# A change to a kernel

A Trainium2 kernel in raw Bass. Each change is traced through the code before it is run; then its result is given, and at the end why.

## The inputs

From the reference program:

~~~python
D_MODEL = 1024
BATCH = 1
SEQ = 256
DEPTH = 2
N_A_LAYERS = DEPTH // 2
N_B_LAYERS = DEPTH - N_A_LAYERS
MLSTM_HEADS = 4
MLSTM_INNER = 2 * D_MODEL
MLSTM_HEAD_DIM = MLSTM_INNER // MLSTM_HEADS
CONV_WIDTH = 4
MLSTM_CHUNK = 128
ATTN_HEADS = 16
ATTN_HEAD_DIM = D_MODEL // ATTN_HEADS
MOBA_BLOCK = 256
MOBA_TOPK = 3
MOBA_QCHUNK = 32
N_EXPERTS = 16
N_GROUPS = 4
EXPERTS_PER_GROUP = N_EXPERTS // N_GROUPS
MOE_TOPK = 2
D_FF_EXPERT = 512
MOE_ROW_BLOCK = 256
DEEPNORM_ALPHA = (2.0 * DEPTH) ** 0.25
DEEPNORM_BETA = (8.0 * DEPTH) ** -0.25
LN_EPS = 1e-5
N_MOD_PER_LAYER = 6
DEPTH_2 = 4
CHUNK = 64
N_MIXERS = 3
EPS = 1e-6
POOL_WINDOWS = (2, 4, 8, 16)
N_POOL_GROUPS = len(POOL_WINDOWS)
POOL_GROUP = D_MODEL // N_POOL_GROUPS
SB_HEAD_DIM = 64
SB_HEADS = D_MODEL // SB_HEAD_DIM
Q_BLOCK = 128
S5_GROUP = 16
S5_GROUPS = D_MODEL // S5_GROUP
S5_STATE = 64
S5_DT_MIN = 1e-3
S5_DT_MAX = 1e-1
MEM_LEN = 256
XA_HEADS = 4
XA_HEAD_DIM = D_MODEL // XA_HEADS
CONV_WIDTH_2 = 3
def setup_inputs(seed=0):
    out = dict(first_inputs(seed))
    for name, value in second_inputs(seed + 1).items():
        if name != "x":
            out[name + "_2"] = value
    return out
def setup_inputs(seed=0):
    import zlib
    import numpy as np
    out = dict(_drawn_inputs(seed))
    spreads = {}
    factors = {'a_gn_g': 8.0,
     'a_skip': 8.0,
     'pool_scale_2': 2.833,
     's5_a_re_2': 64.0,
     's5_a_im_2': 38.192,
     's5_log_dt_2': 38.888,
     's5_b_re_2': 53.048,
     's5_b_im_2': 53.584,
     's5_c_re_2': 54.856,
     's5_c_im_2': 53.768,
     'xa_norm_g_2': 8.0,
     'mem_norm_g_2': 8.0,
     'ffn_conv_b_2': 5.161,
     'final_norm_g_2': 7.629}
    for name, (base, spread) in spreads.items():
        noise = np.random.default_rng([zlib.crc32(name.encode()), seed]).standard_normal(out[name].shape)
        drawn = base * np.exp(spread * noise) if base else spread * noise
        out[name] = __import__('jax').numpy.asarray(drawn.astype(out[name].dtype))
    for name, factor in factors.items():
        out[name] = (out[name] * factor).astype(out[name].dtype)
    return out
~~~

## The kernel

This version passes the check below. Parts that the changes do not touch are left out, as marked.

~~~python
from contextlib import ExitStack
import numpy as np
import concourse.bass as bass
from concourse import mybir
F32 = mybir.dt.float32
F32R = mybir.dt.float32r
ALU = mybir.AluOpType
ACT = mybir.ActivationFunctionType
AX = mybir.AxisListType
P = 128
T = 256
TT = T // P
D = 1024
KD = D // P
# ... lines 15 to 18 left out
MH = 4
MI = 2 * D
MD = MI // MH
NM = MI // P
AH = 16
AD = D // AH
NE = 16
# ... lines 26 to 31 stand in the diff
SP = 64
SC = D // SG
NT5 = SG // 2
G5 = 4
NS5 = 32
XH = 4
XD = D // XH
# ... lines 39 to 41 left out
NSPLIT = 3
NARENA = 17000
SLOT = 2048
NB = 4
# ... lines 46 to 53 left out
NCOLS = 0
for _name, _n in COLS:
# ... lines 56 to 62 stand in the diff
    CONST_AT[_name] = NCONST
    NCONST += _n
ADA_REST = [(v, h) for v in (3, 4, 5, 6, 7, 12, 13, 8, 9, 10, 11) for h in range(4)]
def constants():
    out = np.zeros((P, NCONST), np.float32)
    i, j = np.arange(P)[:, None], np.arange(T)[None, :]
    def put(name, v):
        out[:, CONST_AT[name]:CONST_AT[name] + v.shape[1]] = v
# ... lines 71 to 77 left out
    put("past0", np.where(i < j, 1.0, 0.0))
    put("past1", np.where(i < j[:, :P], 1.0, 0.0))
    cnt = np.stack([1.0 / np.minimum(np.arange(1, T + 1), w) for w in WINDOWS]).reshape(1, -1)
# ... lines 81 to 86 stand in the diff
        self.sem, self.old, self.new, self.n = sem, old, new, 0
    def up(self, *name):
        self.n += 1
        if name:
            self.new[name] = self.n
        return 1
    def named(self, *name):
        self.new[name] = self.n
    def at(self, *name):
        return 1 if self.old is None else self.old[name]
class Waits:
    def __init__(self, eng):
        self.eng, self.met = eng, {}
    def wait_ge(self, sem, value):
        if value > 0 and self.met.get(id(sem), 0) < value:
            self.met[id(sem)] = value
            self.eng.wait_ge(sem, value)
class Book:
    def __init__(self):
        self.counts, self.units, self.unit_at, self.bank = {}, [], {}, {}
class Split:
    def __init__(self, hi, lo):
        self.hi, self.lo = hi, lo
    def __getitem__(self, key):
        return Split(self.hi[key], self.lo[key])
class Views:
    pass
def cols_of(w, c0, n):
    return w[:, c0:c0 + n].rearrange("(k p) n -> p k n", p=P)
def rows_of(w, k0, nk):
    return w[k0 * P:(k0 + nk) * P, :].rearrange("(k p) n -> p k n", p=P)
def row(v):
    return v.rearrange("(a n) -> a n", a=1).broadcast_to([P, v.shape[0]])
def build(nc, A, out, old):
    new = Book()
    ctx = ExitStack()
    with ctx:
        def sb(name, shape):
            return ctx.enter_context(nc.sbuf_tensor(name, shape, F32))
        def sem(name):
            return ctx.enter_context(nc.semaphore(name))
        def count(name):
            return Count(sem(name), None if old is None else old.counts[name], new.counts.setdefault(name, {}))
        ring = [sb(f"ring{i}", [P, SLOT]) for i in range(NSLOT)]
        parts, parts32 = [], []
        for i in range(NSPLIT):
            with nc.sbuf_tensor(f"parts{i}", [P, 2, SLOT], F32R) as part:
# ... lines 134 to 141 left out
        MOD = sb("MOD", [P, 112])
        WR = sb("WR", [P, KD, NE])
        BR = sb("BR", [P, NE])
# ... lines 145 to 150 stand in the diff
        ARENA = sb("ARENA", [P, NARENA])
        RT = sb("RT", [P, D])
        GATE = SHARED[:, :].rearrange("p (g n) -> p g n", g=4)
        MEMN = SHARED[:, 0:2048].rearrange("p (k t) -> p k t", k=KD)
        banks = [ctx.enter_context(nc.psum_tensor(f"bank{i}", [P, 512], F32)) for i in range(8)]
        sums = count("sums_done")
# ... lines 157 to 159 left out
        hi = count("high_parts_done")
        lo = count("low_parts_done")
# ... lines 162 to 168 left out
        def bank2(b):
            return banks[b][:, :].rearrange("p (a t) -> p a t", a=2)
        def const(name, n=None):
            a = CONST_AT[name]
            return CONST[:, a:a + (n or dict(CONSTS)[name])]
# ... lines 174 to 176 left out
        ident = const("ident")
        def bank_of(*key):
            return 4 if old is None else old.bank[key]
        units = [] if old is None else old.units
# ... lines 181 to 185 left out
        for layer in range(DEPTH2):
# ... lines 187 to 195 left out
        class Arena:
# ... lines 197 to 210 left out
            def take2(self, *shape, at=None):
                n = int(np.prod(shape))
                return Split(self.take(*shape, at=at, whole=ARENA_R),
                             self.take(*shape, at=None if at is None else at + n, whole=ARENA_R))
        def mlstm_tiles():
# ... lines 216 to 222 left out
            v.E, v.S, v.ST = a.take(3 * P), a.take(3 * P), a.take(3 * P)
            v.m, v.bn = a.take(16), a.take(TT * 6)
# ... lines 225 to 239 stand in the diff
            v.HT, v.KVH = a.take2(KD, T), a.take2(KD, T)
            v.q, v.k, v.v = a.take(KD, T), a.take(KD, T), a.take(TT, D)
            v.o = a.take2(KD, T, at=2 * KD * T)
# ... lines 243 to 303 left out
        ML, MO, MB, PO = mlstm_tiles(), moe_tiles(), moba_tiles(), pool_tiles()
        ST, XA, FN, S5 = stick_tiles(), cross_tiles(), ffn_tiles(), s5_tiles()
        def powers_steps(C, S, w, n, top):
            while n < top:
                shape = [P, C.shape[1], n]
                cn, sn = (v[:, :, n - 1:n].broadcast_to(shape) for v in (C, S))
                low, high = slice(0, n), slice(n, 2 * n)
# ... lines 311 to 320 left out
            return (m // 2) % 2 == 0
        block = ctx.enter_context(nc.Block())
# ... lines 323 to 330 stand in the diff
                    if before["m"] is None:
                        sp.wait_ge(sums.sem, before["taken"])
                    elif before["m"] % 3 == 2:
                        sp.wait_ge(plo.sem, low_value(before["m"]))
                    else:
                        sp.wait_ge(lo.sem, low_value(before["m"]))
                dst = ring[n % NSLOT][:, 0:size].rearrange("p (k n) -> p k n", k=k)
                eng.dma_start(dst, src).then_inc(slot_landed[n % NSLOT], 16)
# ... lines 339 to 353 stand in the diff
                    pe.wait_ge(slot_landed[n % NSLOT], 16 * (n // NSLOT + 1))
                    return ring[n % NSLOT][:, 0:size].rearrange("p (k n) -> p k n", k=k)
                if m % 3 == 2:
                    pe.wait_ge(plo.sem, low_value(m))
                else:
                    pe.wait_ge(lo.sem, low_value(m))
                return Split(*(parts[m % NSPLIT][:, i, 0:size].rearrange("p (k n) -> p k n", k=k) for i in range(2)))
# ... lines 361 to 368 stand in the diff
            def next_bank(*key):
# ... lines 370 to 376 stand in the diff
                    eng.matmul(o, l.hi, r.lo, start=False, stop=False)
                    return eng.matmul(o, l.lo, r.hi, start=False, stop=stop)
                return eng.matmul(o, l, r, start=start, stop=stop)
            def transposes(b, pairs, *key):
                for at, src in pairs:
                    m, w = src.shape[0], src.shape[1]
                    last = eng.transpose(banks[b][0:w, at:at + m], src, ident[0:m, 0:m])
                last.then_inc(sums.sem, sums.up(*key))
            def to_channels(w, src, nk, n_out, counter, *key):
                for n in range(0, n_out, 2):
                    b = next_bank(*key, n)
                    for j in range(2):
                        for k in range(nk):
                            last = mm(bank2(b)[:, j, :], w[:, k, (n + j) * P:(n + j + 1) * P], src[:, k, :],
                                      k == 0, k == nk - 1)
                    last.then_inc(sums.sem, sums.up(*key, n))
                    frees(b, counter, *key, n)
                taken()
            def to_tokens(w, src, nk, first, end, k0, *key):
                for t in range(TT):
                    for h in range(2):
# ... lines 398 to 400 left out
                        for k in range(nk):
                            last = mm(banks[b][:, :], src[:, k0 + k, t * P:(t + 1) * P],
                                      w[:, k, h * 512:(h + 1) * 512], first and k == 0, end and k == nk - 1)
                        if end:
                            last.then_inc(sums.sem, sums.up(*key, b))
                        else:
                            last.then_inc(sums.sem, sums.up())
# ... lines 408 to 415 left out
            def ada_step(v, h):
# ... lines 417 to 422 left out
                last.then_inc(sums.sem, sums.up("ada", v, h))
                frees(b, vector, "ada", v, h)
                taken()
            def ada_more(n=1):
                for _ in range(n):
                    if ada_rest:
                        ada_step(*ada_rest.pop(0))
# ... lines 430 to 487 left out
            def mlstm():
# ... lines 489 to 505 left out
                last.then_inc(sums.sem, sums.up("gates"))
                frees(b, vector, "gates")
                pe.wait_ge(vector.sem, vector.at("gates"))
                pe.wait_ge(landed["ident"], 16)
# ... lines 510 to 521 left out
                for h in range(MH):
# ... lines 523 to 534 left out
                    last.then_inc(sums.sem, sums.up("qk", h))
# ... lines 536 to 538 left out
                    pe.wait_ge(vector.sem, vector.at("weights", h))
# ... lines 540 to 542 left out
                    pe.wait_ge(scalar.sem, scalar.at("turned", h))
# ... lines 544 to 546 left out
                    for t in range(TT):
                        b = next_bank("hh", h, t)
                        for k in range(t + 1):
                            blk = (0, 1)[t] if k == 0 else 2
                            last = mm(banks[b][:, :], ML.ST[:, blk * P:(blk + 1) * P],
                                      v[:, (0, 1)[t] if k == 0 else 0, :], k == 0, k == t)
                        last.then_inc(sums.sem, sums.up("hh", h, t))
# ... lines 554 to 564 left out
                for s in range(8):
                    w = take(("mlstm_out", s), rows_of(A["a_w_out"], 2 * s, 2), False)
                    to_tokens(w, ML.xc, 2, s == 0, s == 7, 2 * s, "mlstm_out")
# ... lines 568 to 575 stand in the diff
                b = next_bank(*key, "router")
                for t in range(TT):
                    for k in range(KD):
                        last = mm(banks[b][:, t * NE:(t + 1) * NE], MO.H[:, k, t * P:(t + 1) * P], WR[:, k, :],
# ... lines 580 to 615 stand in the diff
                ada_more(4)
                channels(X, vector, "moba")
# ... lines 618 to 640 left out
                def values(g):
# ... lines 642 to 645 left out
                    last.then_inc(sums.sem, sums.up("moba_o", g))
# ... lines 647 to 660 left out
            def early_keys(layer, which):
                pe.wait_ge(vector.sem, vector.at("memory_parts", layer))
# ... lines 663 to 665 left out
            def pool_mixer(layer):
# ... lines 667 to 672 left out
                for t in range(TT):
                    for g in range(4):
# ... lines 675 to 680 left out
                        if g % 2:
                            last.then_inc(sums.sem, sums.up("pool", layer, b))
# ... lines 683 to 809 left out
                    pe.wait_ge(vector.sem, vector.at("memory_parts", layer))
# ... lines 811 to 853 left out
                def up(s):
                    w = take(("ffn_g", layer, s), cols_of(w_up, FF + s * 256, 256))
                    to_channels(w, FN.HT, KD, 2, vector, "ffn_g", layer, s)
                    w = take(("ffn_u", layer, s), cols_of(w_up, s * 256, 256))
                    to_channels(w, FN.HT, KD, 2, vector, "ffn_u", layer, s)
                def down(s):
                    w = take(("ffn_d", layer, s), rows_of(w_dn, 2 * s, 2))
                    pe.wait_ge(vector.sem, vector.at("ffn_hid", layer, s))
                    to_tokens(w, FN.hids[(s // 2) % 3], 2, s == 0, s == KF // 2 - 1, 2 * (s % 2), "ffn_y", layer)
                    sums.named("ffn_down", layer, s)
# ... lines 864 to 887 left out
        def _(eng):
# ... lines 889 to 903 left out
            def low_part(n):
# ... lines 905 to 907 left out
                gp.wait_ge(hi.sem, m + 1)
                eng.tensor_tensor(p[:, 1, 0:size], w, p[:, 0, 0:size].bitcast(F32), ALU.subtract) \
                    .then_inc(plo.sem, 1)
            def ada_more(n=1):
                for _ in range(n):
                    if ada_rest:
                        low_ahead(("ada", *ada_rest.pop(0)))
# ... lines 915 to 943 left out
            def moe(layer):
                key = ("moe", layer)
                ada_more(4)
                load_norm(layer, 1, "ln%d" % (2 * layer), "done")
# ... lines 948 to 965 stand in the diff
            def values(*key, halves=range(2)):
                for s in halves:
# ... lines 968 to 989 left out
            def recurrence(layer):
# ... lines 991 to 998 left out
                def make_table(g):
                    gp.wait_ge(scalar.sem, scalar.at("s5_start", g))
                    C, S = S5.tables[g % 2]
# ... lines 1002 to 1061 left out
        def _(eng):
# ... lines 1063 to 1090 left out
                    sc.wait_ge(sums.sem, before["taken"])
                eng.copy(p[:, 0, 0:size], w).then_inc(hi.sem, 1)
            def order():
                sc.wait_ge(scalar.sem, scalar.n - lag[0])
            def act(o, i, f, *name, bias=0.0, scale=1.0, acc=None):
                order()
                eng.activation(o, i, f, bias=bias, scale=scale, accum_out=acc).then_inc(scalar.sem, scalar.up(*name))
            def copy(o, i, *name):
                order()
                eng.copy(o, i).then_inc(scalar.sem, scalar.up(*name))
# ... lines 1101 to 1103 left out
            def ada_more(n=1):
                for _ in range(n):
                    if ada_rest:
                        high_ahead(("ada", *ada_rest.pop(0)))
# ... lines 1108 to 1119 left out
            def split_high(dst, src, *name, scale=1.0):
                act(dst.hi, src, ACT.Identity, *name, scale=scale)
# ... lines 1122 to 1160 left out
            def mlstm():
# ... lines 1162 to 1175 left out
                for h in range(MH):
                    ada_more(3)
                    E = ML.E
# ... lines 1179 to 1187 left out
                    sc.wait_ge(sums.sem, sums.at("turned", h))
# ... lines 1189 to 1202 left out
                scalar.named("end", "mlstm")
            def moe(layer):
# ... lines 1205 to 1243 stand in the diff
                            for k in range(0, KD, 4):
# ... lines 1245 to 1256 stand in the diff
                fence("moe", 0)
                ada_more(4)
                for t in range(TT):
                    for k in range(0, KD, 4):
                        ks, cs = slice(k, k + 4), slice(t * P, (t + 1) * P)
                        sc.wait_ge(vector.sem, vector.at("moba", "modulated", t, k))
# ... lines 1263 to 1302 left out
            def memory_parts(layer):
                sc.wait_ge(scalar.sem, scalar.n)
                for k in range(KD):
                    split_high(XA.MG[:, k, :], MEMN[:, k, :], "memory_high", layer, k,
                               scale=col("mem_norm_g_2", 8 * layer + k))
# ... lines 1308 to 1362 left out
            def s5(layer):
# ... lines 1364 to 1380 left out
                def start_table(g):
# ... lines 1382 to 1385 left out
                    C, S = S5.tables[g % 2]
# ... lines 1387 to 1510 left out
        def _(eng):
# ... lines 1512 to 1534 left out
            def order():
                ve.wait_ge(vector.sem, vector.n - lag[0])
            def copy(o, i, *name):
                order()
                eng.tensor_copy(o, i).then_inc(vector.sem, vector.up(*name))
            def tt(o, a, b, op, *name):
                order()
                eng.tensor_tensor(o, a, b, op).then_inc(vector.sem, vector.up(*name))
            def ts(o, a, s1, s2, op0, op1, *name):
                order()
                if s2 is None:
                    eng.tensor_scalar(o, a, s1, None, op0).then_inc(vector.sem, vector.up(*name))
                else:
                    eng.tensor_scalar(o, a, s1, s2, op0, op1).then_inc(vector.sem, vector.up(*name))
# ... lines 1549 to 1555 left out
            def reduce(o, i, op, *name, negate=False):
                order()
                if negate:
                    eng.tensor_reduce(o, i, AX.X, op, negate=True).then_inc(vector.sem, vector.up(*name))
                else:
                    eng.tensor_reduce(o, i, AX.X, op).then_inc(vector.sem, vector.up(*name))
# ... lines 1562 to 1588 left out
            def ada_more(n=1):
                for _ in range(n):
                    if ada_rest:
                        ada_step(*ada_rest.pop(0))
            def split_low(dst, src, scale, *name):
                stt(dst.lo, src, scale, dst.hi.bitcast(F32), ALU.mult, ALU.subtract, *name)
# ... lines 1595 to 1678 left out
            def mlstm():
# ... lines 1680 to 1727 left out
                for h in range(MH):
                    ada_more(3)
                    bg, bs = bank_of("gate_rows", h), bank_of("qk", h)
                    E, S = ML.E, ML.S
# ... lines 1732 to 1782 left out
            def moe(layer):
                key = ("moe", layer)
                v = 6 * layer + 3
                fence(*(("mlstm",) if layer == 0 else ("moba",)))
# ... lines 1787 to 1801 stand in the diff
                ve.wait_ge(sums.sem, sums.at(*key, "router"))
                reduce(c2[:, 0:2], L, ALU.max)
                tt(pr, L, wide(c2[:, 0:2]), ALU.subtract, *key, "router")
                vector.named(*key, "logits")
                ve.wait_ge(scalar.sem, scalar.at(*key, "exp"))
# ... lines 1807 to 1826 left out
                ts(w1g, gmw, NEG, -NEG, ALU.mult, ALU.add)
                tt(sel, sel, w1, ALU.add)
# ... lines 1829 to 1869 stand in the diff
            def moba():
                fence("moe", 0)
                ada_more(4)
                for t in range(TT):
                    for k in range(0, KD, 4):
                        ks, cs = slice(k, k + 4), slice(t * P, (t + 1) * P)
                        ve.wait_ge(sums.sem, sums.at("moba", t, k))
                        modulated(t, k, 7, 6, MB.tmp, "moba")("moba", "modulated", t, k)
                        ve.wait_ge(scalar.sem, scalar.at("moba", "high", t, k))
# ... lines 1879 to 2007 left out
            def s5(layer):
# ... lines 2009 to 2067 left out
                V, PR = S5.V, S5.PR
# ... lines 2069 to 2252 left out
    _, names = program(None)
    nc, _ = program(names)
    r = run_bass_kernel_spmd(nc, [arrays], core_ids=[0])
    return r.results[0]["out_0"].reshape(1, T, D)
~~~

## The check

Each version is built for the chip and then run in the instruction-level simulator with its race detector on. The run must end, and the outputs must be finite and agree with the reference within bounds. A version can fail by a data race, a semaphore race, a deadlock, NaN or inf, wrong values, a read of memory that it has not written, or a refusal by the build. The simulator fills memory that was never written with NaN and refuses most reads of bytes that still belong to an earlier tile.

## Change 1, to the kernel above

~~~diff
--- before.py
+++ after.py
@@ -26,6 +26,7 @@
 NG = 4
 EG = NE // NG
 FE = 512
+NU = NE + 3
 DEPTH2 = 4
 WINDOWS = (2, 4, 8, 16)
 SG = 64
@@ -56,7 +57,8 @@
     COL_AT[_name] = NCOLS
     NCOLS += _n
 CONSTS = [("ident", 128), ("dist0", 128), ("dist1", 256), ("causal", 128), ("later", 128), ("negone", 128),
-          ("ones", 128), ("past0", 256), ("past1", 128), ("count", 4 * T), ("prio16", 16), ("prio4", 4)]
+          ("ones", 128), ("past0", 256), ("past1", 128), ("count", 4 * T), ("prio16", 16), ("prio4", 4),
+          ("place", 128), ("slot", 1)]
 CONST_AT = {}
 NCONST = 0
 for _name, _n in CONSTS:
@@ -81,6 +83,8 @@
     put("count", np.broadcast_to(cnt, (P, 4 * T)))
     put("prio16", np.broadcast_to(np.arange(16, 0, -1.0), (P, 16)))
     put("prio4", np.broadcast_to(np.arange(4, 0, -1.0), (P, 4)))
+    put("place", np.broadcast_to(np.arange(1, P + 1.0), (P, P)))
+    put("slot", i + 1.0)
     return out
 class Count:
     def __init__(self, sem, old, new):
@@ -145,6 +149,7 @@
         WIF = sb("WIF", [P, NM, 2 * MH])
         CSIL = sb("CSIL", [P, KD])
         STAT = sb("STAT", [P, 64])
+        BUSY = ctx.enter_context(nc.sbuf_tensor("BUSY", [P, 4], mybir.dt.int32))
         SCR = sb("SCR", [P, P])
         with nc.sbuf_tensor("ARENA_R", [P, NARENA], F32R) as ARENA_R:
             pass
@@ -225,15 +230,25 @@
             return v
         def moe_tiles():
             v, a = Views(), Arena()
-            v.H, v.HT = a.take(KD, T), a.take2(KD, T)
-            v.pr, v.sel, v.w1, v.w2, v.comb = (a.take(TT, NE) for _ in range(5))
+            x = a.take(3, 2 * KD * P, whole=ARENA_R)
+            v.XS = [Split(*(x[:, n, i * KD * P:(i + 1) * KD * P].rearrange("p (k s) -> p k s", k=KD)
+                            for i in range(2))) for n in range(3)]
+            v.XB = [x[:, n, :].rearrange("p (i k s) -> p i k s", i=2, k=KD) for n in range(3)]
+            v.mem = a.take(TT, D, at=2 * 2 * KD * P)
+            v.HR = a.take2(TT, D)
+            v.SIL = [a.take(FE) for _ in range(2)]
+            v.HID = a.take2(4, P)
+            v.H = a.take(KD, T, at=a.at)
+            v.Y = a.take2(D)
+            v.S = a.take(TT, 2 * P, whole=ARENA_R)
+            v.ST = [a.take(T, whole=ARENA_R) for _ in range(4)]
+            v.pr, v.sel, v.w1, v.w2 = (a.take(TT, NE) for _ in range(4))
+            v.place, v.comb = a.take(TT, NU), a.take(TT, NU)
+            v.weight = a.take(4)
             v.c2 = a.take(4)
             v.pairs, v.gs, v.gm = a.take(TT * NG, 6), a.take(TT, NG), a.take(TT, NG)
-            v.HID = [a.take2(4, T) for _ in range(2)]
-            v.CB = [a.take(T) for _ in range(2)]
-            v.SGT = [a.take(2, T) for _ in range(2)]
-            v.PR = [a.take(2, T) for _ in range(2)]
-            v.mem = a.take(TT, D)
+            v.load, v.top = a.take(NE), a.take(8)
+            v.most, v.pick, v.busy = a.take(3, NE), a.take(3, NE), a.take(4)
             return v
         def moba_tiles():
             v, a = Views(), Arena()
@@ -323,8 +338,15 @@
         @block.sync
         def _(eng):
             sp = Waits(eng)
+            busiest = {}
             for n, u in enumerate(units):
                 src = u["src"]
+                if u["spill"]:
+                    layer, o = u["spill"]
+                    if (layer, o) not in busiest:
+                        sp.wait_ge(vector.sem, vector.at("moe", layer, "busiest"))
+                        busiest[layer, o] = eng.value_load(BUSY[0:1, o:o + 1], min_val=0, max_val=NE - 1)
+                    src = u["pick"](busiest[layer, o])
                 k, size = src.shape[1], src.shape[1] * src.shape[2]
                 if n >= NSLOT:
                     before = units[n - NSLOT]
@@ -339,15 +361,15 @@
         @block.tensor
         def _(eng):
             pe = Waits(eng)
-            freed = [None] * 8
+            freed = [[] for _ in range(8)]
             turn = [0]
             split_count = [0]
             ada_rest = list(ADA_REST)
-            def take(key, src, split=True):
+            def take(key, src, split=True, spill=None, pick=None):
                 n = len(new.units)
                 m = split_count[0] if split else None
                 split_count[0] += split
-                new.units.append({"src": src, "m": m, "taken": 1})
+                new.units.append({"src": src, "m": m, "taken": 1, "spill": spill, "pick": pick})
                 new.unit_at[key] = n
                 k, size = src.shape[1], src.shape[1] * src.shape[2]
                 if not split:
@@ -361,8 +383,7 @@
             def taken():
                 new.units[-1]["taken"] = sums.n
             def bank(b, *key):
-                if freed[b]:
-                    counter, name = freed[b]
+                for counter, name in freed[b]:
                     pe.wait_ge(counter.sem, counter.at(*name))
                 new.bank[key] = b
                 return b
@@ -370,7 +391,7 @@
                 turn[0] = (turn[0] + 1) % 4
                 return bank(4 + turn[0], *key)
             def frees(b, counter, *name):
-                freed[b] = (counter, name)
+                freed[b] = [(counter, name)]
             def mm(o, l, r, start, stop):
                 if isinstance(l, Split):
                     eng.matmul(o, l.hi, r.hi, start=start, stop=False)
@@ -568,8 +589,8 @@
                 residual_banks("ln0")
                 sums.named("end", "mlstm")
             def moe(layer):
+                key = ("moe", layer)
                 ada_more(4)
-                key = ("moe", layer)
                 channels(X, vector, *key)
                 pe.wait_ge(landed["wr"], 16)
                 pe.wait_ge(vector.sem, vector.at(*key, "h"))
@@ -580,36 +601,131 @@
                                   k == 0, k == KD - 1)
                 last.then_inc(sums.sem, sums.up(*key, "router"))
                 frees(b, vector, *key, "router")
-                def up(e):
-                    for n in range(2):
-                        w = take((*key, "gate", e, n), cols_of(A["moe_w_gate"][layer, e], 256 * n, 256))
-                        to_channels(w, MO.HT, KD, 2, scalar, *key, "gate", e, n)
-                        if n == 0:
-                            pe.wait_ge(vector.sem, vector.at(*key, "comb"))
-                            b = next_bank(*key, "cb", e)
+                for t in range(TT):
+                    for k in range(0, KD, 4):
+                        b = next_bank(*key, "back", t, k)
+                        transposes(b, [(j * P, MO.H[:, k + j, t * P:(t + 1) * P]) for j in range(4)],
+                                   *key, "back", t, k)
+                        frees(b, vector, *key, "back", t, k)
+                before, ones = const("past0")[:, 0:P], const("ones")
+                pe.wait_ge(vector.sem, vector.at(*key, "mask"))
+                b = next_bank(*key, "places")
+                o = banks[b]
+                mm(o[:, 0:NE], before, MO.w1[:, 0, :], True, True)
+                mm(o[:, NE:2 * NE], ones, MO.w1[:, 0, :], True, False)
+                mm(o[:, NE:2 * NE], before, MO.w1[:, 1, :], False, True)
+                mm(o[:, 2 * NE:3 * NE], ones, MO.w1[:, 0, :], True, False)
+                mm(o[:, 2 * NE:3 * NE], ones, MO.w1[:, 1, :], False, True) \
+                    .then_inc(sums.sem, sums.up(*key, "places"))
+                frees(b, vector, *key, "load")
+                def gather(p, ks):
+                    n = min(2, NU - 2 * p) * P
+                    for k in ks:
+                        b = next_bank(*key, "in", p, k)
+                        pe.wait_ge(vector.sem, vector.at(*key, "one_hot", p))
+                        for i, part in enumerate((MO.HR.hi, MO.HR.lo)):
                             for t in range(TT):
-                                last = mm(banks[b][:, t * P:(t + 1) * P],
-                                          MO.comb[:, t, e:e + 1].broadcast_to([P, P]), ident, True, True)
-                            last.then_inc(sums.sem, sums.up(*key, "cb", e))
-                            frees(b, scalar, *key, "cb", e)
-                        w = take((*key, "up", e, n), cols_of(A["moe_w_up"][layer, e], 256 * n, 256))
-                        to_channels(w, MO.HT, KD, 2, vector, *key, "up", e, n)
-                        if n and layer == 0 and e < 12:
-                            ada_more()
-                def down(e):
-                    for s in range(2):
-                        w = take((*key, "down", e, s), rows_of(A["moe_w_down"][layer, e], 2 * s, 2))
-                        pe.wait_ge(vector.sem, vector.at(*key, "hid", e, 1))
-                        to_tokens(w, MO.HID[e % 2], 2, e == 0 and s == 0, e == NE - 1 and s == 1, 2 * s, *key, "y")
-                    sums.named(*key, "down", e)
-                for e in range(NE):
-                    up(e)
-                    if layer == 1 and e == 3:
+                                last = eng.matmul(banks[b][:, i * T:i * T + n], part[:, t, k * P:(k + 1) * P],
+                                                  MO.S[:, t, 0:n], start=t == 0, stop=t == TT - 1)
+                        last.then_inc(sums.sem, sums.up(*key, "in", p, k))
+                        frees(b, scalar, *key, "in", p, k)
+                        if n > P:
+                            freed[b].append((vector, (*key, "in", p, k)))
+                def places(u):
+                    b = next_bank(*key, "meta", u)
+                    pe.wait_ge(vector.sem, vector.at(*key, "comb" if u < NE else "spill"))
+                    for t in range(TT):
+                        mm(banks[b][:, t * P:(t + 1) * P], MO.place[:, t, u:u + 1].broadcast_to([P, P]), ident,
+                           True, True)
+                    at = u % 2 * P
+                    for t in range(TT):
+                        last = mm(banks[b][:, T:T + 1], MO.S[:, t, at:at + P].bitcast(F32), MO.comb[:, t, u:u + 1],
+                                  t == 0, t == TT - 1)
+                    last.then_inc(sums.sem, sums.up(*key, "meta", u))
+                    frees(b, vector, *key, "meta", u)
+                def weights(name, u, j):
+                    w = A["moe_w_" + name]
+                    k0, nk = (2 * j, 2) if name == "down" else (4 * j, 4)
+                    pick = lambda e: rows_of(w[layer, e], k0, nk)
+                    if u < NE:
+                        return take((*key, name, u, j), pick(u))
+                    return take((*key, name, u, j), pick(0), spill=(layer, u - NE), pick=pick)
+                def up(name, u):
+                    b = next_bank(*key, name, u)
+                    for k in (0, KD - 1):
+                        pe.wait_ge(scalar.sem, scalar.at(*key, "in", u // 2, k))
+                        if u % 2:
+                            pe.wait_ge(vector.sem, vector.at(*key, "in", u // 2, k))
+                    for j in range(2):
+                        w = weights(name, u, j)
+                        for k in range(4):
+                            last = mm(banks[b][:, :], MO.XS[u % 3][:, 4 * j + k, :], w[:, k, :],
+                                      j == 0 and k == 0, j == 1 and k == 3)
+                        last.then_inc(sums.sem, sums.up(*((*key, name, u) if j else ())))
+                        taken()
+                    frees(b, scalar if name == "gate" else vector, *key, name, u)
+                def turn(u):
+                    pe.wait_ge(vector.sem, vector.at(*key, "up", u))
+                    b = next_bank(*key, "turned", u)
+                    transposes(b, [(j * P, MO.SIL[u % 2][:, j * P:(j + 1) * P]) for j in range(4)],
+                               *key, "turned", u)
+                    frees(b, vector, *key, "hid", u)
+                def down(u):
+                    bs = [next_bank(*key, "out", u, h) for h in range(2)]
+                    pe.wait_ge(vector.sem, vector.at(*key, "hid", u))
+                    for j in range(2):
+                        w = weights("down", u, j)
+                        for h, b in enumerate(bs):
+                            for k in range(2):
+                                last = mm(banks[b][:, :], MO.HID[:, 2 * j + k, :], w[:, k, h * 512:(h + 1) * 512],
+                                          j == 0 and k == 0, j == 1 and k == 1)
+                            last.then_inc(sums.sem, sums.up(*((*key, "out", u, h) if j else ())))
+                            if j:
+                                frees(b, vector, *key, "out", u, h)
+                        taken()
+                def scatter(u):
+                    for h in range(2):
+                        pe.wait_ge(vector.sem, vector.at(*key, "out", u, h))
+                    for t in range(TT):
+                        for h in range(2):
+                            b = 2 * t + h
+                            if u == 0:
+                                bank(b, *key, "y", b)
+                            for i, y in enumerate((MO.Y.hi, MO.Y.lo)):
+                                last = eng.matmul(banks[b][:, :], MO.ST[u % 4][:, t * P:(t + 1) * P],
+                                                  y[:, h * 512:(h + 1) * 512], start=u == 0 and i == 0,
+                                                  stop=u == NU - 1 and i == 1)
+                            if u == NU - 1:
+                                last.then_inc(sums.sem, sums.up(*key, "y", b))
+                    if u < NU - 1:
+                        last.then_inc(sums.sem, sums.up(*key, "scattered", u))
+                gather(0, range(KD))
+                places(0)
+                places(1)
+                for u in range(-1, NU):
+                    if u + 1 < NU:
+                        up("gate", u + 1)
+                    if u < 0 and layer == 1:
                         channels(MO.mem, scalar, "mem")
-                    if e:
-                        down(e - 1)
-                sums.named(*key, "last_up")
-                down(NE - 1)
+                    if u >= 0:
+                        turn(u)
+                    if u >= 1:
+                        scatter(u - 1)
+                    if u + 1 < NU:
+                        up("up", u + 1)
+                    if u == NU - 2:
+                        sums.named(*key, "last_up")
+                    if u >= 0:
+                        down(u)
+                    p = (u + 3) // 2
+                    if 2 * p < NU:
+                        gather(p, range(4) if u % 2 else range(4, KD))
+                        if u % 2 == 0:
+                            for n in range(2 * p, min(2 * p + 2, NU)):
+                                places(n)
+                    if layer == 0 and 0 <= u < 12:
+                        ada_more()
+                scatter(NU - 1)
                 residual_banks("ln%d" % (2 * layer + 1))
                 sums.named("end", "moe", layer)
             def moba():
@@ -948,18 +1064,13 @@
                 if layer == 1:
                     gp.wait_ge(sums.sem, sums.at("end", "moba"))
                     load("mem", MO.mem, A["mem_2"].rearrange("(t p) n -> p t n", p=P))
-                def down(e):
-                    for s in range(2):
-                        low_ahead((*key, "down", e, s))
-                for e in range(NE):
-                    for n in range(2):
-                        low_ahead((*key, "gate", e, n))
-                        low_ahead((*key, "up", e, n))
-                        if n and layer == 0 and e < 12:
-                            ada_more()
-                    if e:
-                        down(e - 1)
-                down(NE - 1)
+                for u in range(-1, NU):
+                    for name, n in (("gate", u + 1), ("up", u + 1), ("down", u)):
+                        for j in range(2):
+                            if 0 <= n < NU:
+                                low_ahead((*key, name, n, j))
+                    if layer == 0 and 0 <= u < 12:
+                        ada_more()
             def project(*key, units_=range(4)):
                 for s in units_:
                     low_ahead((*key, s))
@@ -1205,39 +1316,29 @@
                 key = ("moe", layer)
                 fence(*(("mlstm",) if layer == 0 else ("moba",)))
                 ada_more(4)
+                sc.wait_ge(vector.sem, vector.at(*key, "logits"))
+                act(MO.pr, MO.pr, ACT.Exp, *key, "exp")
                 for t in range(TT):
                     for k in range(0, KD, 4):
-                        ks, cs = slice(k, k + 4), slice(t * P, (t + 1) * P)
-                        sc.wait_ge(vector.sem, vector.at(*key, "modulated", t, k))
-                        split_high(MO.HT[:, ks, cs], MO.H[:, ks, cs], *key, "high", t, k)
-                sc.wait_ge(vector.sem, vector.at(*key, "logits"))
-                act(MO.pr, MO.pr, ACT.Exp, *key, "exp")
-                def up(e):
-                    i = e % 2
-                    for n in range(2):
-                        high_ahead((*key, "gate", e, n))
-                        sc.wait_ge(sums.sem, sums.at(*key, "gate", e, n, 0))
-                        if e:
-                            sc.wait_ge(vector.sem, vector.at(*key, "hid", e - 1, n))
-                        act(MO.SGT[n], bank2(bank_of(*key, "gate", e, n, 0)), ACT.Silu, *key, "gate", e, n, 0)
-                        if n == 0:
-                            sc.wait_ge(sums.sem, sums.at(*key, "cb", e))
-                            if e >= 2:
-                                sc.wait_ge(vector.sem, vector.at(*key, "hid", e - 2, 1))
-                            copy(MO.CB[i], banks[bank_of(*key, "cb", e)][:, 0:T], *key, "cb", e)
-                        high_ahead((*key, "up", e, n))
-                        if n and layer == 0 and e < 12:
-                            ada_more()
-                        sc.wait_ge(vector.sem, vector.at(*key, "product", e, n))
-                        if e >= 2:
-                            sc.wait_ge(sums.sem, sums.at(*key, "down", e - 2))
-                        split_high(MO.HID[i][:, 2 * n:2 * n + 2, :], MO.PR[n], *key, "hid_high", e, n)
-                def down(e):
-                    for s in range(2):
-                        high_ahead((*key, "down", e, s))
-                for e in range(NE):
-                    up(e)
-                    if layer == 1 and e == 3:
+                        sc.wait_ge(sums.sem, sums.at(*key, "back", t, k))
+                        split_high(MO.HR[:, t, k * P:(k + 4) * P], banks[bank_of(*key, "back", t, k)][:, :],
+                                   *key, "back", t, k)
+                def gather(p, ks):
+                    for k in ks:
+                        sc.wait_ge(sums.sem, sums.at(*key, "in", p, k))
+                        both = banks[bank_of(*key, "in", p, k)][:, :].rearrange("p (i u s) -> p i u s", i=2, u=2)
+                        copy(MO.XB[2 * p % 3][:, :, k, :], both[:, :, 0, :], *key, "in", p, k)
+                gather(0, range(KD))
+                for u in range(-1, NU):
+                    if u + 1 < NU:
+                        for j in range(2):
+                            high_ahead((*key, "gate", u + 1, j))
+                        sc.wait_ge(sums.sem, sums.at(*key, "gate", u + 1))
+                        if u >= 1:
+                            sc.wait_ge(sums.sem, sums.at(*key, "turned", u - 1))
+                        act(MO.SIL[(u + 1) % 2], banks[bank_of(*key, "gate", u + 1)][:, :], ACT.Silu,
+                            *key, "gate", u + 1)
+                    if u < 0 and layer == 1:
                         sc.wait_ge(landed["mem"], 16)
                         rms_scalar(MO.mem, "mem")
                         for t in range(TT):
@@ -1245,12 +1346,32 @@
                                 sc.wait_ge(sums.sem, sums.at("mem", t, k))
                                 copy(MEMN[:, k:k + 4, t * P:(t + 1) * P],
                                      banks[bank_of("mem", t, k)][:, :].rearrange("p (a b) -> p a b", a=4), "mem", t, k)
-                    if e:
-                        down(e - 1)
-                if layer == 1:
-                    sc.wait_ge(sums.sem, sums.at(*key, "last_up"))
-                    memory_parts(0)
-                down(NE - 1)
+                    if u >= 0:
+                        sc.wait_ge(sums.sem, sums.at(*key, "turned", u))
+                        if u >= 1:
+                            sc.wait_ge(sums.sem, sums.at(*key, "out", u - 1, 1))
+                        split_high(MO.HID, banks[bank_of(*key, "turned", u)][:, :].rearrange("p (k s) -> p k s", k=4),
+                                   *key, "hid_high", u)
+                    if u + 1 < NU:
+                        for j in range(2):
+                            high_ahead((*key, "up", u + 1, j))
+                    if u >= 0:
+                        for j in range(2):
+                            high_ahead((*key, "down", u, j))
+                        for h in range(2):
+                            sc.wait_ge(sums.sem, sums.at(*key, "out", u, h))
+                            if u >= 1:
+                                sc.wait_ge(sums.sem, sums.at(*key, "scattered", u - 1))
+                            split_high(MO.Y[:, h * 512:(h + 1) * 512], banks[bank_of(*key, "out", u, h)][:, :],
+                                       *key, "out_high", u, h)
+                    p = (u + 3) // 2
+                    if 2 * p < NU:
+                        gather(p, range(4) if u % 2 else range(4, KD))
+                    if layer == 0 and 0 <= u < 12:
+                        ada_more()
+                    if u == NU - 2 and layer == 1:
+                        sc.wait_ge(sums.sem, sums.at(*key, "last_up"))
+                        memory_parts(0)
                 residual("ln%d" % (2 * layer + 1))
                 scalar.named("end", "moe", layer)
             def moba():
@@ -1787,15 +1908,12 @@
                 ada_more(4)
                 for t in range(TT):
                     for k in range(0, KD, 4):
-                        ks, cs = slice(k, k + 4), slice(t * P, (t + 1) * P)
                         ve.wait_ge(sums.sem, sums.at(*key, t, k))
                         add = modulated(t, k, v + 1, v, MO.H, *key)
                         vector.named(*key, t, k)
                         add(*key, "modulated", t, k)
-                        ve.wait_ge(scalar.sem, scalar.at(*key, "high", t, k))
-                        split_low(MO.HT[:, ks, cs], MO.H[:, ks, cs], 1.0)
                 vector.named(*key, "h")
-                pr, sel, w1, w2, comb, c2 = MO.pr, MO.sel, MO.w1, MO.w2, MO.comb, MO.c2
+                pr, sel, w1, w2, c2 = MO.pr, MO.sel, MO.w1, MO.w2, MO.c2
                 pairs, gs, gm = MO.pairs, MO.gs, MO.gm
                 wide = lambda x, n=NE: x.unsqueeze(2).broadcast_to([P, TT, n])
                 L = banks[bank_of(*key, "router")][:, 0:TT * NE].rearrange("p (t e) -> p t e", t=TT)
@@ -1829,41 +1947,101 @@
                 first_max(w1, sel, NE, "prio16")
                 stt(sel, w1, -2.0 * NEG, sel, ALU.mult, ALU.add)
                 first_max(w2, sel, NE, "prio16")
-                tt(w1, w1, w2, ALU.add)
-                tt(comb, w1, pr, ALU.mult)
-                reduce(c2[:, 0:2], comb, ALU.add)
+                tt(w1, w1, w2, ALU.add, *key, "mask")
+                for t in range(TT):
+                    for k in range(0, KD, 4):
+                        ve.wait_ge(scalar.sem, scalar.at(*key, "back", t, k))
+                        split_low(MO.HR[:, t, k * P:(k + 4) * P], banks[bank_of(*key, "back", t, k)][:, :], 1.0,
+                                  *key, "back", t, k)
+                place, comb, load = MO.place, MO.comb, MO.load
+                ve.wait_ge(sums.sem, sums.at(*key, "places"))
+                at = banks[bank_of(*key, "places")]
+                stt(place[:, :, 0:NE], at[:, 0:2 * NE].rearrange("p (t e) -> p t e", t=TT), 1.0, w1,
+                    ALU.add, ALU.mult)
+                stt(load, at[:, 2 * NE:3 * NE], 32.0, const("prio16"), ALU.mult, ALU.add, *key, "load")
+                def one_hot(p):
+                    n = min(2, NU - 2 * p)
+                    if p:
+                        ve.wait_ge(sums.sem, sums.at(*key, "meta", 2 * p - 1))
+                    for t in range(TT):
+                        tt(MO.S[:, t, 0:n * P].rearrange("p (u s) -> p u s", u=n),
+                           const("place").unsqueeze(1).broadcast_to([P, n, P]),
+                           place[:, t, 2 * p:2 * p + n].unsqueeze(2).broadcast_to([P, n, P]), ALU.is_equal,
+                           *((*key, "one_hot", p) if t else ()))
+                def gather(p, ks):
+                    if 2 * p + 1 < NU:
+                        for k in ks:
+                            ve.wait_ge(sums.sem, sums.at(*key, "in", p, k))
+                            both = banks[bank_of(*key, "in", p, k)][:, :].rearrange("p (i u s) -> p i u s", i=2, u=2)
+                            copy(MO.XB[(2 * p + 1) % 3][:, :, k, :], both[:, :, 1, :], *key, "in", p, k)
+                def places(u):
+                    o = banks[bank_of(*key, "meta", u)]
+                    ve.wait_ge(sums.sem, sums.at(*key, "meta", u))
+                    tt(MO.ST[u % 4], o[:, 0:T], const("slot").broadcast_to([P, T]), ALU.is_equal)
+                    copy(MO.weight[:, u % 4:u % 4 + 1], o[:, T:T + 1], *key, "meta", u)
+                one_hot(0)
+                tt(comb[:, :, 0:NE], w1, pr, ALU.mult)
+                reduce(c2[:, 0:2], comb[:, :, 0:NE], ALU.add)
                 recip(c2[:, 0:2], c2[:, 0:2])
-                tt(comb, comb, wide(c2[:, 0:2]), ALU.mult, *key, "comb")
-                def up(e):
-                    i = e % 2
-                    for n in range(2):
-                        low_ahead((*key, "gate", e, n))
-                        low_ahead((*key, "up", e, n))
-                        b = bank_of(*key, "up", e, n, 0)
-                        ve.wait_ge(sums.sem, sums.at(*key, "up", e, n, 0))
-                        ve.wait_ge(scalar.sem, scalar.at(*key, "cb", e))
-                        tt(MO.PR[n], bank2(b), MO.CB[i].unsqueeze(1).broadcast_to([P, 2, T]), ALU.mult,
-                           *key, "up", e, n, 0)
-                        if n and layer == 0 and e < 12:
-                            ada_more()
-                        ve.wait_ge(scalar.sem, scalar.at(*key, "gate", e, n, 0))
-                        tt(MO.PR[n], MO.PR[n], MO.SGT[n], ALU.mult, *key, "product", e, n)
-                        ve.wait_ge(scalar.sem, scalar.at(*key, "hid_high", e, n))
-                        split_low(MO.HID[i][:, 2 * n:2 * n + 2, :], MO.PR[n], 1.0, *key, "hid", e, n)
-                def down(e):
-                    for s in range(2):
-                        low_ahead((*key, "down", e, s))
-                for e in range(NE):
-                    up(e)
-                    if layer == 1 and e == 3:
+                tt(comb[:, :, 0:NE], comb[:, :, 0:NE], wide(c2[:, 0:2]), ALU.mult, *key, "comb")
+                gather(0, range(KD))
+                places(0)
+                places(1)
+                def spill():
+                    most, pick = MO.most, MO.pick
+                    order()
+                    eng.max(MO.top, load).then_inc(vector.sem, vector.up())
+                    tt(most, load.unsqueeze(1).broadcast_to([P, 3, NE]),
+                       MO.top[:, 0:3].unsqueeze(2).broadcast_to([P, 3, NE]), ALU.is_equal)
+                    tt(pick, most, const("prio16").unsqueeze(1).broadcast_to([P, 3, NE]), ALU.mult)
+                    reduce(MO.busy[:, 0:3], pick, ALU.add)
+                    ts(BUSY[:, 0:3], MO.busy[:, 0:3], -1.0, float(NE), ALU.mult, ALU.add, *key, "busiest")
+                    for t in range(TT):
+                        for x in (place, comb):
+                            tt(pick, most, x[:, t, 0:NE].unsqueeze(1).broadcast_to([P, 3, NE]), ALU.mult)
+                            reduce(x[:, t, NE:NU], pick, ALU.add)
+                    ts(place[:, :, NE:NU], place[:, :, NE:NU], float(-P), None, ALU.add, None, *key, "spill")
+                for u in range(-1, NU):
+                    p = (u + 3) // 2
+                    if u % 2 and 2 * p < NU:
+                        one_hot(p)
+                    if u + 1 < NU:
+                        for j in range(2):
+                            low_ahead((*key, "gate", u + 1, j))
+                    if u < 0 and layer == 1:
                         ve.wait_ge(landed["mem"], 16)
                         rms(MO.mem, MO.mem, None, "mem")
-                    if e:
-                        down(e - 1)
-                if layer == 1:
-                    ve.wait_ge(sums.sem, sums.at(*key, "last_up"))
-                    memory_parts(0)
-                down(NE - 1)
+                    if u >= 0:
+                        ve.wait_ge(scalar.sem, scalar.at(*key, "hid_high", u))
+                        split_low(MO.HID, banks[bank_of(*key, "turned", u)][:, :].rearrange("p (k s) -> p k s", k=4),
+                                  1.0, *key, "hid", u)
+                    if u + 1 < NU:
+                        for j in range(2):
+                            low_ahead((*key, "up", u + 1, j))
+                        ve.wait_ge(scalar.sem, scalar.at(*key, "gate", u + 1))
+                        ve.wait_ge(sums.sem, sums.at(*key, "up", u + 1))
+                        sil, n = MO.SIL[(u + 1) % 2], (u + 1) % 4
+                        stt(sil, banks[bank_of(*key, "up", u + 1)][:, :], MO.weight[:, n:n + 1], sil, ALU.mult,
+                            ALU.mult, *key, "up", u + 1)
+                    if u >= 0:
+                        for j in range(2):
+                            low_ahead((*key, "down", u, j))
+                        for h in range(2):
+                            ve.wait_ge(scalar.sem, scalar.at(*key, "out_high", u, h))
+                            split_low(MO.Y[:, h * 512:(h + 1) * 512], banks[bank_of(*key, "out", u, h)][:, :], 1.0,
+                                      *key, "out", u, h)
+                    if 2 * p < NU:
+                        gather(p, range(4) if u % 2 else range(4, KD))
+                        if u % 2 == 0:
+                            for n in range(2 * p, min(2 * p + 2, NU)):
+                                places(n)
+                    if u == 0:
+                        spill()
+                    if layer == 0 and 0 <= u < 12:
+                        ada_more()
+                    if u == NU - 2 and layer == 1:
+                        ve.wait_ge(sums.sem, sums.at(*key, "last_up"))
+                        memory_parts(0)
                 residual(2 * layer + 1, "ln%d" % (2 * layer + 1), ((layer, 1), (*key, "y")),
                          ("moba",) if layer == 0 else ("second",))
                 vector.named("end", "moe", layer)
~~~

### Trace

1. Hunks in order.
- Constants: `NU = NE + 3` = 19; `place` (128 columns) and `slot` (1 column) join CONST.
- SBUF: `BUSY`, int32 [P,4].
- `moe_tiles`: new arena layout.
- Sync: `value_load` of `BUSY`, and `pick` for spill units.
- PE bookkeeping: `freed` holds a list per bank.
- PE moe: back transposes, places, gather, meta, gate/up, turn, down, scatter. Rotating banks 4 to 7, accumulators 0 to 3.
- Pool: low parts in the new unit order.
- Scalar: `HR`, `XB`, `SIL`, `HID`, `Y` high parts.
- Vector: `S`, `ST`, `weight`, `XB` odd units, low parts, `spill`.

2. Arena, in words.
- `x` takes 3*2048 = 6144. `mem` is at 4096..6144. `HR` ends at 10240, `SIL` at 11264, `HID` at 12288.
- `H` sits at 12288..14336 through `at=a.at`, and `Y` (2048) covers the same range if `at=` does not advance the cursor. `S` then ends at 14848, `ST` at 15872, and the small tiles at 16272, under 17000.
- The body of `take` is left out. The attention tiles use `at=` to reuse `KVH`, which fits a non-advancing cursor but does not prove it.
- Does `Y` overwrite a live `H`? `H` is last read by the `"back"` transposes. `Y` is first written after `"out", 0, h`, later on the same PE queue, where matmuls complete in order. The overlap is safe.

3. Routing arithmetic.
- `before` is i<j, so the places bank holds the number of earlier tokens. `stt(place..., 1.0, w1, ALU.add, ALU.mult)` gives rank 1..256, or 0.
- Unit e takes ranks 1..128. The spill columns subtract 128. Can a fourth expert overflow? 4*129 = 516 exceeds the 512 assignments, so three spills are enough.
- `load` is 32*count + prio with distinct prio, so the `eng.max` top three are distinct and `most` is one-hot. `BUSY` = 16 - prio = e, an exact integer within 0..15.
- A non-member has spill place -128 and matches no slot.

4. PSUM groups.
- In places, each column group is finished before the next `start`. In meta, the two place blocks are single matmuls, then column T does start, add. In gather, the i=0 pair ends before i=1 starts. A start clears bits and not data, so no finished sum is lost.
- In scatter, banks 0..3 each get one start at u=0, i=0 and a stop at u=18. Nothing else opens groups there.
- `meta` gives row place[n] on every partition. Comparing it with `slot` gives the transposed one-hot `ST`.

5. `XS` with three slots.
- u=-1: p=1 writes unit 2 to slot 2 and unit 3 to slot 0. Unit 0 used slot 0, but its gate and up matmuls precede `gather(1, range(4))` on PE, and both copies wait on `"in", 1, k`.
- u=1: p=2 writes units 4 and 5 to slots 1 and 2. `up(2)` has run, and unit 3 stays in slot 0.
- u=15: p=9 writes only unit 18 to slot 0, n=128, and `if 2 * p + 1 < NU` skips the vector copy. Unit 15 is finished.
- Readers wait for k=0 and k=7 on scalar, and also on vector when u is odd. All eight k are done by then.

6. `S`, `ST`, `weight`.
- `one_hot(p)` waits on `meta, 2p-1`, which PE issues after all of `gather(p-1)`. For u=-1 that is meta 1, already issued.
- At even u, `places(u+2)` and `places(u+3)` overwrite the `ST` entries of u-2 and u-1. `scatter(u-1)` precedes those meta matmuls on PE. The weights of u-2 and u-1 are spent as well.
- Spill columns: `places(16)` waits `"spill"`, and `one_hot(8)` follows `spill()` on vector. Nothing reads unwritten `comb`.

7. `SIL`, `HID`, `Y`.
- Silu for u+1 waits `turned, u-1`, the same parity. `HID` high waits `out, u-1, 1`. `Y` high waits `scattered, u-1`, which exists up to u-1 = 17. Each low part waits on its high part, so scalar and vector read those banks in turn.

8. Gather bank. `"in", p, k` is read by scalar at `both[:, :, 0, :]` and by vector at `both[:, :, 1, :]`. Each waits only on `sums.at(*key, "in", p, k)`. Does anything order the two reads?
- Nothing printed does. The PSUM page of the Trainium skill says a ScalarE read and a VectorE read of one bank and quadrant collide on silicon even at disjoint columns.
- Neither changes bytes, and they write different `XB` slots, so there is no read/write or write/write hazard. The appended `freed` entry keeps PE from rewriting the bank before both finish. Whether this simulator flags read against read is not shown. This stays the open risk.

9. Deadlock by bank rotation.
- A middle step u takes gate, turned, up, out0, out1, then four gather banks, then two meta banks when u is even, then in layer 0 an `ada` bank for u from 0 to 11.
- out1 reuses the gate bank, freed by Silu, which scalar runs before `hid_high`. gather k=0 reuses turned (freed by `hid`), k=1 reuses up, and k=2 and 3 reuse out. All those releases precede the gather reads on their engines.
- At the start the fourth back transpose needs the router bank, freed before scalar's exp. The places bank needs vector `back`, which follows `mask`. No cycle.

10. Weight units.
- PE order is gate(u+1), up(u+1), down(u), ada, and the other three engines use that order. Each unit is 2048 words: [4,512] or [2,1024]. The bodies of the look-ahead helpers are left out.
- A look-ahead of two units needs the unit before the current one taken. After `high_ahead` of up j=1 that is up j=0, behind only `turn(u)` and `scatter(u-1)`, whose inputs exist.

11. Sync. It waits on `"busiest"`, written in vector step 0, long before unit 16 is needed. Layer 1 rewrites `BUSY` after vector has consumed weights whose DMAs followed the layer 0 `value_load`, so that is ordered. `pick` binds its own `w`, `k0` and `nk`. Indexing the DRAM tensor with a register value is bounded by `max_val=NE - 1`.

12. `mem` and `MG`.
- `mem` lies in slot 2, and is transposed on PE before `gather(1, ...)`, so scalar's write of unit 2 follows. The load waits for PE's moba end, whose output product is the last reader of 4096..8192.
- `MG` is 4096 words at an unseen address. In the passing layout `HID` began at 6372 and the words from old `mem` to the end are 17000-13028 = 3972, too few. So `MG` lay below 6372, now spent `XS` and `HR` after `last_up`.

13. Operand legality.
- `HR`, `XB`, `S`, `ST`, `Y` are F32R with F32R partners. The meta weight product uses `bitcast(F32)` against F32 `comb`. Every vector instruction has at most one PSUM tensor input. Pool touches no PSUM.
- `past0`, `ones`, `place` and `slot` depend on CONST loads that are left out.

14. Weighing. No printed line gives wrong values, a cycle, or an unordered write. The riskiest new access is the paired scalar and vector read of the gather bank. Its reuse is closed by `freed[b].append((vector, (*key, "in", p, k)))`, but the simultaneous reads are not ordered, and a strict bank-conflict check would report them first as B. Next come the dynamic `pick` and the `at=a.at` cursor. The forecast is a pass, with that reserve.

Verdict before the run: it passes the check (chance of passing: 62 in 100).

### Result

The version failed with a data race.

~~~text
PsumBankConflict: PSUM bank conflict (core 0): DVE READ(bank6) and the earlier Activation READ(bank6) both use PSUM bank 6, partitions 0-31, and nothing orders them: the earlier instruction is Activation instruction #79 and engine DVE is only synchronized with Activation instructions through #78.
Prior Instruction I-18535 : ACT TensorCopy wait:S[scalar_done]>=75 out=[dt.float32r@ARENA_R_set:[[17000, 128], [1024, 2], [1, 128]]] in=[dt.float32@bank6_set:[[512, 128], [256, 2], [1, 128]]]  update:S[scalar_done]++1
Current Instruction I-23352 : DVE TensorCopy wait:S[vector_done]>=377 out=[dt.float32r@ARENA_R_set+2048:[[17000, 128], [1024, 2], [1, 128]]] in=[dt.float32@bank6_set+128:[[512, 128], [256, 2], [1, 128]]]  update:S[vector_done]++1
Prior Instruction Traceback:
  File 
~~~

## Trying a fix

Step 8 of the trace already found this fault. Activation #79 is scalar's `copy` of `both[:, :, 0, :]`, the DVE read at bank6+128 is vector's of `both[:, :, 1, :]`, and vector has seen Activation only through #78. Vector's wait must name scalar's `"in", p, k`.

~~~diff
--- before.py
+++ after.py
@@ -1972,5 +1972,5 @@
                     if 2 * p + 1 < NU:
                         for k in ks:
-                            ve.wait_ge(sums.sem, sums.at(*key, "in", p, k))
+                            ve.wait_ge(scalar.sem, scalar.at(*key, "in", p, k))
                             both = banks[bank_of(*key, "in", p, k)][:, :].rearrange("p (i u s) -> p i u s", i=2, u=2)
                             copy(MO.XB[(2 * p + 1) % 3][:, :, k, :], both[:, :, 1, :], *key, "in", p, k)
~~~

Scalar's copy itself waits for the gather matmuls, so waiting for its count orders vector after both the PE write and the ACT read, as the `"back"`, `"hid"` and `"out"` pairs already do. Scalar's copy of a given k waits for nothing that vector does after this wait, so no cycle is added. Other banks read by both engines are ordered. The remaining risk is a hidden fault in `pick`, the arena layout or `memory_parts`. Chance of passing: 77 in 100.

The patched version passed the check.

The run confirms that the new wait orders the two reads; the patched version was not run on a chip. The patch cures the fault: within one gather bank vector's read may now neither overlap scalar's nor come before it; reads of different gather banks may still overlap. "Other banks read by both engines are ordered" holds for the printed pairs; how `residual` reads banks 0 to 3 is left out, and there only the passing run supports it. "Vector's wait must name scalar's" is too strong: scalar could wait for vector instead, or one engine could read both halves of a bank.

## Why change 1 failed

The deciding rule stands in the PSUM page of the Trainium skill: accesses by two different engines to one bank and quadrant must be kept apart, reads against reads and disjoint columns included. Before the change, the expert loop gave each rotating bank one reader: scalar for `"gate"` and `"cb"`, vector for `"up"`.

On a chip. A chip would be harmed when the reads overlap. The page measured ScalarE-read with VectorE-read raising `PSUM_COLLISION` on 20 of 20 executes, with mostly wrong data. Both engines here wait for the same increment; whether they overlap on silicon was not run.

The trace in hindsight. Step 8 found the pair and the absent ordering, then discounted both. "Neither changes bytes ... so there is no read/write or write/write hazard" applied an ordinary memory rule to PSUM, although the same step cited the page on colliding reads. The page says such reads return wrong data, so `XB` itself is at risk. Step 8 also left open whether the simulator flags read against read; the failing run shows that it does. Step 14 repeated the discount and forecast a pass.

Step 12 overstates its bound. Old `HID[0]` spans 6372..8420, and `down(14)` precedes `"last_up"`, so `MG` could have reached 8420 rather than lying wholly below 6372. The step also left out the old `CB`, `SGT` and `PR` (10468..13028), mostly spent by then, so its count from old `mem` alone does not exclude a higher address. The printed lines do not settle where `MG` lies; the patched version keeps this layout and passed, which bears out that the placement is safe. The try showed no second fault.

To carry over. When a change splits the evacuation of one PSUM bank between ScalarE and VectorE, look for waits that order the two reads, direct or through other waits, wherever both touch the same quadrant, even at disjoint columns. A shared wait on the matmul's semaphore and a later release to PE do not order them.
